# A change to a kernel

A Trainium2 kernel in raw Bass. Each change is traced through the code before it is run; then its result is given, and at the end why.

## The inputs

From the reference program:

~~~python
D_MODEL = 1024
BATCH = 1
SEQ = 1024
DEPTH = 2
MIX_WIDTH = D_MODEL
GROUP_WIDTH = MIX_WIDTH // 4
SSD_HEAD_DIM = 64
SSD_HEADS = GROUP_WIDTH // SSD_HEAD_DIM
SSD_N_GROUPS = 2
SSD_STATE = 128
SSD_CONV = 4
SSD_CHUNK = 128
SSD_XBC = GROUP_WIDTH + 2 * SSD_N_GROUPS * SSD_STATE
RET_HEAD_DIM = 64
RET_HEADS = GROUP_WIDTH // RET_HEAD_DIM
RET_CHUNK = 128
ROPE_BASE = 10000.0
LRU_BLOCKS = 4
LRU_BLOCK_DIM = GROUP_WIDTH // LRU_BLOCKS
LRU_CONV = 4
LRU_C = 8.0
GLA_HEADS = 4
GLA_VAL_DIM = GROUP_WIDTH // GLA_HEADS
GLA_KEY_DIM = GLA_VAL_DIM // 2
GLA_GATE_RANK = 16
GLA_GATE_NORM = 16.0
GLA_CHUNK = 64
D_FF = -(-8 * D_MODEL // (3 * 256)) * 256
DEEPNORM_ALPHA = (2 * DEPTH) ** 0.25
DEEPNORM_BETA = (8 * DEPTH) ** -0.25
EPS = 1e-5
IN_WIDTH = sum(IN_SPLITS)
kernel_name = 'hybrid_ssd_retnet_rglru_gla_deepnorm_adaln'
~~~

The reference program's inputs, by name, type and shape:

~~~text
x: float32 [1, 1024, 1024]
c: float32 [1, 1024]
positions: int32 [1, 1024]
w_ada: float32 [2, 1024, 6144]
b_ada: float32 [2, 6144]
w_in: float32 [2, 1024, 3348]
ssd_conv_w: float32 [2, 4, 768]
ssd_conv_b: float32 [2, 768]
ssd_dt_bias: float32 [2, 4]
ssd_a_log: float32 [2, 4]
ssd_d: float32 [2, 4]
ssd_norm_w: float32 [2, 256]
ret_norm_w: float32 [2, 256]
lru_conv_w: float32 [2, 4, 256]
lru_conv_b: float32 [2, 256]
lru_wa: float32 [2, 4, 64, 64]
lru_ba: float32 [2, 256]
lru_wx: float32 [2, 4, 64, 64]
lru_bx: float32 [2, 256]
lru_lambda: float32 [2, 256]
gla_wg2: float32 [2, 16, 128]
gla_bg: float32 [2, 128]
gla_norm_w: float32 [2, 256]
w_out: float32 [2, 1024, 1024]
ln1_w: float32 [2, 1024]
ln1_b: float32 [2, 1024]
ffn_w_up: float32 [2, 1024, 5632]
ffn_w_down: float32 [2, 2816, 1024]
ln2_w: float32 [2, 1024]
ln2_b: float32 [2, 1024]
~~~

## The kernel

This version passes the check below. Parts that the changes do not touch are left out, as marked.

~~~python
import math
from contextlib import ExitStack
import numpy as np
import concourse.bass as bass
import concourse.mybir as mybir
F32 = mybir.dt.float32
F32R = mybir.dt.float32r
I32 = mybir.dt.int32
ALU = mybir.AluOpType
ACT = mybir.ActivationFunctionType
P = 128
D = 1024
T = 1024
DEPTH = 2
KD = D // P
HALF = 512
# ... lines 17 to 20 left out
D_FF = 2816
NF = D_FF // P
PART = 6
# ... lines 24 to 30 left out
IN_SEGMENTS = [(COL_Z, 8), (COL_RET, 8), (COL_GLA_QKV, 4), (COL_GLA_R, 2), (COL_LRU_X, 2), (COL_LRU_GATE, 2)]
N_IN = sum(n for _, n in IN_SEGMENTS)
FULL_PARTS = NF // PART
LAST_PART = NF - FULL_PARTS * PART
N_TILES = N_IN + KD + 2 * NF + (FULL_PARTS + 1) * KD
ADA_PAIRS = 24
ROWS = {}
_n = 0
# ... lines 39 to 42 left out
    ROWS[_name] = (_n, _count)
    _n += _count
N_ROWS = _n
CONST = {}
_n = 0
# ... lines 48 to 146 left out
_n = 0
for _step in ORDER:
    UNIT[_step] = _n
    _n += UNITS_OF.get(_step[0], 0)
UNIT_OUT = _n
MISC = {}
_n = 0
# ... lines 154 to 168 stand in the diff
        self.sem = ctx.enter_context(nc.semaphore(name))
        self.name, self.layer, self.before, self.step = name, layer, before, step
        self.counted = 0
        Signal.all.append(self)
    def inc(self, instruction, times=1):
        self.counted += times
        instruction.then_inc(self.sem, self.step)
    def at(self, l, n):
        return l * (self.layer * self.step) + n * self.step + self.before * self.step
def build(nc, a, out):
    Signal.all = []
    ctx = ExitStack()
    with ctx:
        KB = 1024
# ... lines 183 to 188 left out
        def place(name, shape, dt=F32, at=None):
            if at is None:
                at = region(4 * int(np.prod(shape[1:])))
            return nc.alloc_sbuf_tensor_at(name, shape, dt, offset=at)
        op_hi = place("op_hi", [P, KD, T], F32R)
        op_lo = place("op_lo", [P, KD, T], F32R)
        ada_first = nc.alloc_sbuf_tensor_at("ada_first", [P, KD, 2 * D], F32, offset=place_at[0] - 64 * KB)
        w_raw = [place(f"w_raw{i}", [P, KD, P]) for i in range(2)]
        w_hi = [place(f"w_hi{i}", [P, KD, P], F32R) for i in range(2)]
        w_lo = [place(f"w_lo{i}", [P, KD, P], F32R) for i in range(2)]
        ada_raw = [place(f"ada_raw{i}", [P, 4, 256]) for i in range(2)]
        ada_sum = [place(f"ada_sum{i}", [P, 256]) for i in range(2)]
        X = region(32 * KB)
        Y = region(48 * KB)
        TMP = region(16 * KB)
        ax = place("ax", [P, KD, T], at=X)
        act_hi = place("act_hi", [P, PART, T], F32R, at=Y)
        act_lo = place("act_lo", [P, PART, T], F32R, at=Y + 24 * KB)
# ... lines 207 to 214 left out
        tmp = place("tmp", [P, 8, HALF], at=TMP)
# ... lines 216 to 226 left out
        par = place("par", [P, N_ROWS])
        par_rows = place("par_rows", [N_ROWS, P])
        b_ada = place("b_ada_columns", [P, DEPTH, 48])
# ... lines 230 to 235 stand in the diff
        lru_w = place("lru_w", [P, 2, 2, P])
        gate_w = place("gate_w", [16, P])
# ... lines 238 to 240 left out
        stat = place("stat", [P, 4, 32])
        te = place("te", [P, 8])
        ring = [ctx.enter_context(nc.psum_tensor(f"ring{i}", [P, HALF], F32)) for i in range(4)]
        core = [ctx.enter_context(nc.psum_tensor(f"core{i}", [P, HALF], F32)) for i in range(4)]
        residual = nc.dram_tensor("residual", (KD, P, T), F32, kind="Internal").ap()
        rotary = nc.dram_tensor("rotary", (2, P, T), F32, kind="Internal").ap()
        def signal(name, layer, before=0, step=1):
            return Signal(ctx, nc, name, layer, before, step)
# ... lines 249 to 257 left out
        split_done = signal("split_done", N_TILES)
        half_done = signal("half_done", N_TILES)
        tile_done = signal("tile_done", N_TILES, 2)
# ... lines 261 to 270 left out
        residual_loaded = signal("residual_loaded", 1, 0, 16)
        rotary_saved = signal("rotary_saved", 0, 1, 16)
# ... lines 273 to 280 stand in the diff
        conv_tanh = signal("conv_tanh", 6)
        small_copied = signal("small_copied", 2)
# ... lines 283 to 296 left out
        z_sq = signal("z_sq", 32)
        ln_dev = signal("ln_dev", 4)
        up_tanh = signal("up_tanh", 2 * NF)
        up_hi = signal("up_hi", 2 * NF)
        c_copied = signal("c_copied", 0, 1)
# ... lines 302 to 308 stand in the diff
        gla_final = signal("gla_final", 4)
        par_ready = signal("par_ready", 1)
# ... lines 311 to 333 left out
        sums_made = signal("sums_made", 32)
        ln_var = signal("ln_var", 4)
        ln_rstd = signal("ln_rstd", 4)
        ln_norm = signal("ln_norm", 32)
        up_act = signal("up_act", 2 * NF)
        up_lo = signal("up_lo", 2 * NF, 2)
        c_ready = signal("c_ready", 0, 1)
        mod_first = signal("mod_first", 0, 1)
# ... lines 342 to 345 left out
        ret_pre_done = signal("ret_pre_done", NCH)
        ret_b_done = signal("ret_b_done", NCH)
# ... lines 348 to 353 stand in the diff
            return const[rows, first:first + n]
        def col(name, i=0):
            first, _ = ROWS[name]
            return par[:, first + i:first + i + 1]
        ident, eps, one = cst("ident"), cst("eps"), cst("one")
        def chunk(c, n=CH):
            return slice(c * n, (c + 1) * n)
        def half_of(h):
            return slice(h * HALF, (h + 1) * HALF)
# ... lines 363 to 379 left out
        def _(sp):
# ... lines 381 to 393 left out
            sp.wait_ge(rotary_made.sem, 1)
            rotary_saved.inc(sp.dma_start(rotary.rearrange("a p t -> p a t"), angle[:, 2:4, :]))
            sp.wait_ge(rotary_saved.sem, 16)
            with sp.Fori(0, DEPTH) as l:
                def layer_of(name, at=None):
                    return a[name][bass.ds(l if at is None else at, 1)]
                def load_tile(slot, n, name, row0, rows, col0, times=1):
                    sp.wait_ge(raw_free[slot].sem, raw_free[slot].at(l, n))
# ... lines 402 to 404 left out
                def load_ada_pair(pair, layer, col0, times=1):
                    for q in range(2):
                        src = layer_of("w_ada", layer).rearrange("a m n -> (a m) n")[
                            512 * q:512 * q + 512, bass.ds(col0, 256)]
                        sp.wait_ge(ada_raw_free[q].sem, ada_raw_free[q].at(l, pair + (1 - q)))
                        ada_loaded[q].inc(sp.dma_start(ada_raw[q][:], src.rearrange("(k p) n -> p k n", p=P)), times)
                sp.wait_ge(ada_raw_free[0].sem, ada_raw_free[0].at(l, 0))
# ... lines 412 to 425 left out
                sp.wait_ge(zeroed.sem, 1)
                for m, name in enumerate(("lru_wa", "lru_wx")):
                    for k in range(4):
                        r = slice(64 * (k % 2), 64 * (k % 2) + 64)
# ... lines 430 to 436 stand in the diff
                def ada_source(pair):
                    return (None, 2048 + 256 * pair) if pair < 16 else ((l + 1) % DEPTH, 256 * (pair - 16))
                t = 0
                for first, count in IN_SEGMENTS:
# ... lines 441 to 467 left out
            for c in range(NCH):
                sp.wait_ge(out_copied.sem, 2 * c + 2)
                out_saved.inc(sp.dma_start(out[0, chunk(c), :], x_rows[:, c, :]))
            sp.wait_ge(out_saved.sem, 16 * NCH)
        @block.gpsimd
        def _(pool):
            zeroed.inc(pool.memset(lru_w[:], 0.0))
            for s in range(2):
                pool.sem_inc(raw_free[s].sem, 1)
                pool.sem_inc(ada_raw_free[s].sem, 1)
            pool.wait_ge(c_ready.sem, 1)
            with pool.Fori(0, DEPTH) as l:
                def split(slot, tile, rows, times=1):
# ... lines 481 to 484 left out
                    split_done.inc(pool.drain(), times)
                def sum_ada(pair, times):
                    raw = ada_raw[0]
                    pool.wait_ge(ada_loaded[0].sem, ada_loaded[0].at(l, pair + 1))
# ... lines 489 to 492 left out
                    pool.wait_ge(ada_sum_used.sem, ada_sum_used.at(l, pair))
                    ada_raw_free[0].inc(pool.tensor_tensor(ada_sum[0][:], raw[:, 0, :], raw[:, 1, :], ALU.add), times)
                    ada_summed[0].inc(pool.drain(), times)
                pool.wait_ge(small_loaded.sem, small_loaded.at(l, 2))
                pool.wait_ge(tile_done.sem, tile_done.at(l, 0))
# ... lines 498 to 500 left out
                pool.sem_inc(pool_passed.sem, 1)
# ... lines 502 to 530 left out
        def _(pe):
            pe.sem_inc(tile_done.sem, 2)
            pe.sem_inc(ada_sum_used.sem, 1)
            def transpose(out_, in_):
                return pe.transpose(out_, in_, ident[0:in_.shape[0], 0:in_.shape[0]])
# ... lines 536 to 542 left out
            for n in range(3, 19):
                h, k = divmod(n - 3, KD)
                if n >= 4:
                    pe.wait_ge(bank_free[n % 4].sem, n // 4)
# ... lines 547 to 552 left out
            pe.wait_ge(bank_free[3].sem, 19 // 4)
# ... lines 554 to 561 left out
            with pe.Fori(0, DEPTH) as l:
                def enter(unit4, bank):
                    pe.wait_ge(bank_free[bank].sem, bank_free[bank].at(l, unit4))
                    return ring[bank]
# ... lines 566 to 568 left out
                def large(ps, slot, rows, hi, lo):
                    for k in range(rows):
                        pe.matmul(ps[:], w_hi[slot][:, k, :], hi(k), start=(k == 0), stop=False)
                        pe.matmul(ps[:], w_hi[slot][:, k, :], lo(k), start=False, stop=False)
                        last = pe.matmul(ps[:], w_lo[slot][:, k, :], hi(k), start=False, stop=(k == rows - 1))
                    return last
                def operand(h):
                    return (lambda k: op_hi[:, k, half_of(h)]), (lambda k: op_lo[:, k, half_of(h)])
                for step in ORDER:
                    kind, n = step[0], (step[1] if len(step) > 1 else 0)
                    if kind == "params":
                        pe.wait_ge(rows_loaded.sem, rows_loaded.at(l, 15))
                        ps = bank_of(step)
                        unit_done.inc(transpose(ps[:, 0:N_ROWS], par_rows[:]))
                    elif kind == "small":
                        if n == 0:
                            pe.wait_ge(small_split.sem, small_split.at(l, 1))
# ... lines 586 to 592 stand in the diff
                            last = pe.matmul(ps[:], w_l, hi(k), start=False, stop=(k == KD - 1))
                        unit_done.inc(last)
                    elif kind == "proj":
                        h = step[2]
                        if h == 0:
                            pe.wait_ge(split_done.sem, split_done.at(l, n + 1))
# ... lines 599 to 776 left out
                    elif kind == "lru":
                        pe.wait_ge(lru_xr.sem, lru_xr.at(l, n + 1))
                        u = 0
                        for h in range(2):
                            for m in range(2):
                                ps = bank_of(step, u)
# ... lines 783 to 830 stand in the diff
                        for s in range(2):
                            pe.wait_ge(split_done.sem, split_done.at(l, (i + t2) * 2 + (s + 1)))
                            for h in range(2):
                                ps = enter(i + unit4, 2 * s + h)
                                last = large(ps, s, size, lambda k: act_hi[:, k, half_of(h)],
                                             lambda k: act_lo[:, k, half_of(h)])
                                (tile_done if h else half_done).inc(last, times * KD // 2)
                u4, t2 = UNIT_FFN // 4, (N_IN + KD) // 2
                with pe.Fori(0, FULL_PARTS) as part:
                    ffn_part(part * (PART + 4) + u4, part * (PART + 4) + t2, PART, FULL_PARTS)
                    ffn_down(part * (PART + 4) + (u4 + PART), part * (PART + 4) + (t2 + PART), PART,
# ... lines 842 to 850 stand in the diff
                for i in range(4):
                    last = transpose(ring[n % 4][:, chunk(i)], ax[:, 4 * g + i, chunk(c)])
                unit_done.inc(last, 0)
        @block.scalar
        def _(act):
            def f(out_, in_, func, **k):
                return act.activation(out_, in_, func, **k)
            act.wait_ge(c_copied.sem, 1)
            c_tanh.inc(f(c_col[:, 1, :], c_col[:, 0, :], ACT.Tanh, scale=0.5), 1)
            for n in range(3, 19):
# ... lines 861 to 871 stand in the diff
                def products(step, i=0):
                    u = UNIT[step] + i
                    if step[0] == "proj":
                        wait(tile_done if step[2] else half_done, step[1] + 1)
                    else:
                        wait(unit_done, MISC[step] + i + 1)
# ... lines 878 to 907 stand in the diff
                        lam = col("lru_lambda")
                        act.drain()
                        first = ROWS["lru_lambda"][0]
                        lam = par[:, first:first + 2]
# ... lines 912 to 1032 left out
                    elif kind == "y_split":
                        h, k = divmod(n, KD)
                        if k == 0:
                            wait(tile_done if h else half_done, N_IN)
# ... lines 1037 to 1041 left out
                            wait(gla_final, 2 * h + k - 5)
                        if n == 8:
# ... lines 1044 to 1074 stand in the diff
                            act.wait_ge((tile_done if h else half_done).sem,
                                        (tile_done if h else half_done).at(l, (i + t2) * 2 + 1))
                            act.wait_ge(up_lo.sem, up_lo.at(l, (i + f0) * 2 + (h - 1)))
                            up_tanh.inc(f(tmp[:, h, :], ring[2 * h][:], ACT.Tanh, scale=0.5), times * size)
# ... lines 1079 to 1084 left out
                t2 = (N_IN + KD) // 2
                with act.Fori(0, FULL_PARTS) as part:
                    ffn_part(part * (PART + 4) + t2, part * PART, PART, FULL_PARTS)
                    with act.Fori(0, KD // 2) as i:
                        for s in range(2):
                            n2 = i + part * (PART + 4) + (t2 + PART)
# ... lines 1091 to 1097 stand in the diff
                f(x_rows[:, c, half_of(g)], ring[n % 4][:], ACT.Copy, scale=1 / ALPHA)
                bank_free[n % 4].inc(act.drain(), 0)
                out_copied.inc(act.drain(), 0)
        @block.vector
        def _(dve):
            def tt(out_, a_, b_, op):
                return dve.tensor_tensor(out_, a_, b_, op)
            def ts(out_, a_, s0, s1, op0, op1=ALU.bypass):
                return dve.tensor_scalar(out_, a_, s0, s1, op0, op1) if s1 is not None else \
                    dve.tensor_scalar(out_, a_, s0, None, op0)
            def stt(out_, a_, s, b_, op0, op1):
                return dve.scalar_tensor_tensor(out=out_, in0=a_, scalar=s, in1=b_, op0=op0, op1=op1)
# ... lines 1110 to 1127 left out
            dve.sem_inc(up_lo.sem, 2)
            dve.wait_ge(unit_done.sem, 1)
            bank_free[0].inc(dve.tensor_copy(c_col[:, 0, :], ring[0][:, 0:KD]), 0)
            c_copied.inc(dve.drain(), 1)
            for l in range(DEPTH):
                dve.wait_ge(unit_done.sem, 2 + l)
# ... lines 1134 to 1158 left out
            rotary_made.inc(ts(angle[:, 2, :], angle[:, 2, :], -2.0, 1.0, ALU.mult, ALU.add), 0)
            dve.wait_ge(unit_done.sem, UNITS_0)
# ... lines 1161 to 1166 stand in the diff
                def products(step, i=0):
                    u = UNIT[step] + i
                    if step[0] == "proj":
                        wait(tile_done if step[2] else half_done, step[1] + 1)
                    elif step[0] == "ada":
                        wait(ada_sum_used, step[1] + 1)
                    else:
                        wait(unit_done, MISC[step] + i + 1)
# ... lines 1175 to 1188 stand in the diff
                        dve.drain()
                        last = stt(out_[:, s:T], in_[:, 0:T - s], weight(s), out_[:, s:T], ALU.mult, ALU.add)
                    return last
                gate_n = 0
                for step in ORDER:
                    kind, n = step[0], (step[1] if len(step) > 1 else 0)
                    if kind == "params":
# ... lines 1196 to 1213 left out
                        first = ROWS["lru_bx"][0]
# ... lines 1215 to 1241 left out
                    elif kind == "ada":
                        ps = products(step)
                        to, first = (mod, 2 * n) if n < 16 else (mod_next, 2 * n - 32)
                        free(step, tt(to[:, first:first + 2], ps[:, 0:2], b_mod[:, 2 * n:2 * n + 2], ALU.add))
                        if n == ADA_PAIRS - 1:
                            dve.drain()
                            ts(mod[:, 16:24], mod[:, 16:24], 1.0, 1 / ALPHA, ALU.add, ALU.mult)
# ... lines 1249 to 1254 stand in the diff
                            gate_n += 1
                            wait(gate_tanh, gate_n)
                            o = y[:, gate_slot[n], half_of(h)]
                            free(step, stt(o, o, 1.0, ring[UNIT[step] % 4][:], ALU.add, ALU.mult))
# ... lines 1259 to 1483 left out
                    elif kind == "y_split":
                        h, k = divmod(n, KD)
                        wait(y_hi, n + 1)
                        y_lo.inc(tt(op_lo[:, k, half_of(h)], y[:, k, half_of(h)],
                                    op_hi[:, k, half_of(h)].bitcast(F32), ALU.subtract))
                def add_products(d, h, bank, signal, tile, gate):
# ... lines 1490 to 1546 stand in the diff
                            n = (i + f0) * 2 + (h + 1)
                            dve.wait_ge(up_tanh.sem, up_tanh.at(l, n))
                            bank_free[2 * h].inc(stt(tmp[:, 2 + h, :], tmp[:, h, :], 1.0, ring[2 * h][:],
                                                     ALU.add, ALU.mult), times * size)
                            done = tile_done if h else half_done
                            dve.drain()
                            dve.wait_ge(done.sem, done.at(l, (i + t2) * 2 + 2))
                            bank_free[2 * h + 1].inc(tt(tmp[:, 4 + h, :], tmp[:, 2 + h, :], ring[2 * h + 1][:],
                                                        ALU.mult), times * size)
                            up_act.inc(dve.drain(), times * size)
                            dve.wait_ge(up_hi.sem, up_hi.at(l, n))
                            hidden = lambda t: t[:, bass.ds(i, 1), half_of(h)].rearrange("p a t -> p (a t)")
                            up_lo.inc(tt(hidden(act_lo), tmp[:, 4 + h, :], hidden(act_hi).bitcast(F32),
                                         ALU.subtract), times * size)
# ... lines 1561 to 1566 stand in the diff
                            bank_free[bank].inc(add_products(
                                d, h, bank, tile_done if h else half_done,
# ... lines 1569 to 1575 stand in the diff
        "ssd_d", "ssd_norm_w", "ret_norm_w", "lru_conv_w", "lru_conv_b", "lru_wa", "lru_ba", "lru_wx", "lru_bx",
        "lru_lambda", "gla_wg2", "gla_bg", "gla_norm_w", "w_out", "ln1_w", "ln1_b", "ffn_w_up", "ffn_w_down",
        "ln2_w", "ln2_b"]
def kernel(**inputs):
# ... lines 1580 to 1584 left out
    arrays, args = {}, {}
    for name in _INS + ["const"]:
        v = constants() if name == "const" else _np.ascontiguousarray(inputs[name])
        arrays[f"in_{name}"] = v
        args[name] = nc.dram_tensor(f"in_{name}", v.shape, _mybir.dt.from_np(v.dtype), kind="ExternalInput").ap()
# ... lines 1590 to 1593 left out
~~~

## The check

Each version is built for the chip and then run in the instruction-level simulator with its race detector on. The run must end, and the outputs must be finite and agree with the reference within bounds. A version can fail by a data race, a semaphore race, a deadlock, NaN or inf, wrong values, a read of memory that it has not written, or a refusal by the build. The simulator fills memory that was never written with NaN and refuses most reads of bytes that still belong to an earlier tile. The race detector takes semaphore waits and drains, with what follows from them, as order. Queue order serves between TensorE's matmuls and transposes, except in the row-tile case below; on another engine it does not order a compute instruction's write after an earlier compute instruction's read, whatever the distance. It also counts as data races, when nothing orders them, two engines on one PSUM bank and 32-partition quadrant, reads included; two matmuls from different row tiles of one tiling mode into one bank and quadrant; and two Pool instructions in which different Q7 cores both read or both write the same 16 partitions, the cores being counted from each operand's start partition. A wait on an engine's compute instruction covers its earlier compute instructions. Most reads of SBUF or PSUM bytes last written under another tensor's name are refused, padding included.

## Change 1, to the kernel above

~~~diff
--- before.py
+++ after.py
@@ -154,15 +154,12 @@
 for _step in ORDER:
     MISC[_step] = _n
     _n += 0 if _step[0] in ("proj", "ada") else UNITS_OF.get(_step[0], 0)
-MISC_LN1 = _n
-MISC_LN2 = MISC_LN1 + 8
-N_MISC = MISC_LN2 + 8
-UNIT_LN1 = UNIT_OUT + 2 * KD
-UNIT_FFN = UNIT_LN1 + 8
-UNIT_LN2 = UNIT_FFN + 4 * NF + 2 * KD * (FULL_PARTS + 1)
-UNITS = UNIT_LN2 + 8
+N_MISC = _n
+UNIT_FFN = UNIT_OUT + 2 * KD
+UNITS = UNIT_FFN + 4 * NF + 2 * KD * (FULL_PARTS + 1)
 UNITS_0 = 20
-assert UNIT_FFN % 4 == 0 and UNIT_LN2 % 4 == 0 and UNITS % 4 == 0 and UNITS_0 % 4 == 0
+assert UNIT_FFN % 4 == 0 and UNITS % 4 == 0 and UNITS_0 % 4 == 0
+NORM_UNITS = [divmod(i, 2) for i in range(2 * KD - 4)] + [(KD - 2, 0), (KD - 1, 0), (KD - 2, 1), (KD - 1, 1)]
 class Signal:
     all = []
     def __init__(self, ctx, nc, name, layer, before=0, step=1):
@@ -230,6 +227,7 @@
         b_ada_rows = place("b_ada_rows", [48, DEPTH, P])
         mod = place("mod", [P, 32])
         mod_next = place("mod_next", [P, 16])
+        fold = place("fold", [P, 4, KD])
         b_mod = place("b_mod", [P, 48])
         c_rows = place("c_rows", [KD, P])
         c_col = place("c_col", [P, 2, KD])
@@ -273,8 +271,8 @@
         rotary_loaded = signal("rotary_loaded", 1, 0, 16)
         bank_free = [signal(f"bank_free{i}", UNITS // 4, UNITS_0 // 4) for i in range(4)]
         unit_done = signal("unit_done", N_MISC, UNITS_0)
-        ax_ready = signal("ax_ready", 16, 16)
-        h_value = signal("h_value", 32)
+        ax_half1 = signal("ax_half1", 2, 1)
+        h_value = signal("h_value", 32, 16)
         y_hi = signal("y_hi", 16)
         gate_tanh = signal("gate_tanh", 12)
         raw_copied = signal("raw_copied", 36)
@@ -302,7 +300,8 @@
         c_tanh = signal("c_tanh", 0, 1)
         angle_sin = signal("angle_sin", 0, 1)
         out_copied = signal("out_copied", 0, 16)
-        h_lo = signal("h_lo", 32)
+        ax_half0 = signal("ax_half0", 2, 1)
+        h_lo = signal("h_lo", 32, 16)
         y_lo = signal("y_lo", 16)
         y_final = signal("y_final", 2)
         lru_final = signal("lru_final", 4)
@@ -348,6 +347,8 @@
         gla_pre_done = signal("gla_pre_done", NCH)
         gla_b_done = signal("gla_b_done", NCH)
         gla_c_done = signal("gla_c_done", NCH)
+        ln_summed = signal("ln_summed", 4)
+        ln_spread = signal("ln_spread", 4)
         out_saved = signal("out_saved", 0, 8, 16)
         def cst(name, rows=slice(None)):
             first, n = CONST[name]
@@ -430,7 +431,8 @@
                         lru_w_loaded.inc(sp.dma_start(lru_w[r, m, k // 2, r],
                                                       layer_of(name).rearrange("a k i j -> (a k) i j")[k]))
                 lru_w_loaded.inc(sp.dma_start(gate_w[:], layer_of("gla_wg2").rearrange("a r n -> (a r) n")))
-                sp.wait_ge(ax_ready.sem, ax_ready.at(l, 0))
+                sp.wait_ge(ax_half0.sem, ax_half0.at(l, 0))
+                sp.wait_ge(ax_half1.sem, ax_half1.at(l, 0))
                 residual_saved.inc(sp.dma_start(residual.rearrange("k p t -> p k t"), ax[:]))
                 sp.wait_ge(tile_done.sem, tile_done.at(l, 0))
                 rotary_loaded.inc(sp.dma_start(cos_sin[:], rotary.rearrange("a p t -> p a t")))
@@ -586,7 +588,7 @@
                         ps = bank_of(step)
                         hi, lo = operand(n)
                         for k in range(KD):
-                            pe.wait_ge(h_lo.sem, h_lo.at(l, 8 * n + k + 1))
+                            pe.wait_ge(h_lo.sem, h_lo.at(l, 8 * n + k - 15))
                             w_h, w_l = (t[:, k * 48:k * 48 + P] for t in (small_hi, small_lo))
                             pe.matmul(ps[:], w_h, hi(k), start=(k == 0), stop=False)
                             pe.matmul(ps[:], w_h, lo(k), start=False, stop=False)
@@ -783,48 +785,62 @@
                                 unit_done.inc(pe.matmul(ps[:], lru_w[:, m, n, :], gb[:, 2 + n, half_of(h)],
                                                         start=True, stop=True))
                                 u += 1
-                with pe.Fori(0, KD // 2) as i:
-                    for s in range(2):
-                        pe.wait_ge(split_done.sem, split_done.at(l, i * 2 + (N_IN + s + 1)))
-                        for h in range(2):
-                            u = UNIT_OUT + 2 * s + h
-                            ps = enter(i + u // 4, u % 4)
-                            hi, lo = operand(h)
-                            for k in range(KD):
-                                pe.wait_ge(y_lo.sem, y_lo.at(l, 8 * h + k + 1))
-                                pe.matmul(ps[:], w_hi[s][:, k, :], hi(k), start=(k == 0), stop=False)
-                                pe.matmul(ps[:], w_hi[s][:, k, :], lo(k), start=False, stop=False)
-                                last = pe.matmul(ps[:], w_lo[s][:, k, :], hi(k), start=False, stop=(k == KD - 1))
-                            (tile_done if h else half_done).inc(last, KD // 2)
-                def layer_norm(which, unit):
-                    for h in range(2):
-                        pe.wait_ge(sums_made.sem, sums_made.at(l, 16 * which + 15 + h))
-                        for q in range(2):
-                            ps = enter((unit + q) // 4, (unit + q) % 4)
-                            for c in range(4):
-                                last = pe.matmul(ps[:, c:c + 1], tmp[:, 2 * q + h, chunk(c)], one, start=True, stop=True)
-                            unit_done.inc(last)
-                        pe.wait_ge(ln_rstd.sem, ln_rstd.at(l, 2 * which + h + 1))
-                        for q in range(2):
-                            ps = enter((unit + 2 + q) // 4, (unit + 2 + q) % 4)
-                            for c in range(4):
-                                last = transpose(ps[:, chunk(c)], stat[:, q, c:c + 1].to_broadcast([P, P]))
-                            unit_done.inc(last)
-                        unit += 4
-                layer_norm(0, UNIT_LN1)
+                def ln_sums(which, h):
+                    pe.wait_ge(sums_made.sem, sums_made.at(l, 16 * which + (16 if h else 14)))
+                    for q in range(2):
+                        for c in range(4):
+                            last = pe.matmul(core[2 * h][:, 4 * q + c:4 * q + c + 1], tmp[:, 2 * q + h, chunk(c)], one,
+                                             start=True, stop=True)
+                    ln_summed.inc(last)
+                def ln_wide(which, h):
+                    pe.wait_ge(ln_rstd.sem, ln_rstd.at(l, 2 * which + h + 1))
+                    for q in range(2):
+                        for c in range(4):
+                            last = transpose(core[2 * h + q][:, chunk(c)],
+                                             stat[:, 2 * h + q, c:c + 1].to_broadcast([P, P]))
+                    ln_spread.inc(last)
+                def before_norm(which, pair, unit4, tile2, rows, hi, lo, ready):
+                    last_pair = isinstance(pair, int)
+                    for d, h in (NORM_UNITS[-4:] if last_pair else NORM_UNITS[:4]):
+                        s, i = d % 2, (NORM_UNITS.index((d, h)) % 4)
+                        if h == 0:
+                            pe.wait_ge(split_done.sem, split_done.at(l, tile2 * 2 + (s + 1)))
+                        if (d, h) == (KD - 1, 1):
+                            ln_sums(which, 0)
+                        ps = enter(unit4, i)
+                        for k in range(rows):
+                            ready(h, k)
+                            pe.matmul(ps[:], w_hi[s][:, k, :], hi(h, k), start=(k == 0), stop=False)
+                            pe.matmul(ps[:], w_hi[s][:, k, :], lo(h, k), start=False, stop=False)
+                            last = pe.matmul(ps[:], w_lo[s][:, k, :], hi(h, k), start=False, stop=(k == rows - 1))
+                        (tile_done if h else half_done).inc(last, 1 if last_pair else KD // 2 - 1)
+                    if last_pair:
+                        ln_wide(which, 0)
+                        ln_sums(which, 1)
+                        ln_wide(which, 1)
+                def projection_and_norm(which, unit4, tile2, rows, hi, lo, ready):
+                    with pe.Fori(0, KD // 2 - 1) as i:
+                        before_norm(which, i, i + unit4, i + tile2, rows, hi, lo, ready)
+                    n = KD // 2 - 1
+                    before_norm(which, n, n + unit4, n + tile2, rows, hi, lo, ready)
+                projection_and_norm(0, UNIT_OUT // 4, N_IN // 2, KD,
+                                    lambda h, k: op_hi[:, k, half_of(h)], lambda h, k: op_lo[:, k, half_of(h)],
+                                    lambda h, k: pe.wait_ge(y_lo.sem, y_lo.at(l, 8 * h + k + 1)))
                 def ffn_part(unit4, t2, size, times):
                     with pe.Fori(0, size) as i:
                         for h in range(2):
-                            hi, lo = operand(h)
                             for s in range(2):
                                 if h == 0:
                                     pe.wait_ge(split_done.sem, split_done.at(l, (i + t2) * 2 + (s + 1)))
-                                if h == 0 and s == 0:
-                                    pe.wait_ge(h_lo.sem, h_lo.at(l, 24))
-                                if h == 1 and s == 0:
-                                    pe.wait_ge(h_lo.sem, h_lo.at(l, 32))
                                 ps = enter(i + unit4, 2 * h + s)
-                                (tile_done if h else half_done).inc(large(ps, s, KD, hi, lo), times * size)
+                                for k in range(KD):
+                                    if s == 0:
+                                        pe.wait_ge(h_lo.sem, h_lo.at(l, 8 * h + k + 1))
+                                    hi, lo = op_hi[:, k, half_of(h)], op_lo[:, k, half_of(h)]
+                                    pe.matmul(ps[:], w_hi[s][:, k, :], hi, start=(k == 0), stop=False)
+                                    pe.matmul(ps[:], w_hi[s][:, k, :], lo, start=False, stop=False)
+                                    last = pe.matmul(ps[:], w_lo[s][:, k, :], hi, start=False, stop=(k == KD - 1))
+                                (tile_done if h else half_done).inc(last, times * size)
                 def ffn_down(unit4, t2, size, lo_count, times):
                     with pe.Fori(0, KD // 2) as i:
                         pe.wait_ge(up_lo.sem, lo_count)
@@ -842,9 +858,11 @@
                              up_lo.at(l, (part + 1) * (2 * PART)), FULL_PARTS)
                 done = FULL_PARTS * (PART + 4)
                 ffn_part(u4 + done, t2 + done, LAST_PART, 1)
-                ffn_down(u4 + done + LAST_PART, t2 + done + LAST_PART, LAST_PART, up_lo.at(l, 2 * NF), 1)
-                layer_norm(1, UNIT_LN2)
-            pe.wait_ge(ax_ready.sem, ax_ready.at(DEPTH, 0))
+                projection_and_norm(1, u4 + done + LAST_PART, t2 + done + LAST_PART, LAST_PART,
+                                    lambda h, k: act_hi[:, k, half_of(h)], lambda h, k: act_lo[:, k, half_of(h)],
+                                    lambda h, k: pe.wait_ge(up_lo.sem, up_lo.at(l, 2 * NF)) if k == 0 else None)
+            pe.wait_ge(ax_half0.sem, ax_half0.at(DEPTH, 0))
+            pe.wait_ge(ax_half1.sem, ax_half1.at(DEPTH, 0))
             for n in range(2 * NCH):
                 c, g = divmod(n, 2)
                 pe.wait_ge(bank_free[n % 4].sem, bank_free[n % 4].at(DEPTH, n // 4))
@@ -861,11 +879,19 @@
                 h, k = divmod(n - 3, KD)
                 act.wait_ge(unit_done.sem, n + 1)
                 bank_free[n % 4].inc(f(ax[:, k, half_of(h)], ring[n % 4][:], ACT.Copy, scale=ALPHA), 0)
-            act.sem_inc(ax_ready.sem, 15)
-            act.drain().then_inc(ax_ready.sem, 1)
+            ax_half1.inc(act.drain(), 0)
             act.wait_ge(angle_ready.sem, 1)
             f(angle[:, 2, :], angle[:, 0, :], ACT.Sin, scale=0.5)
             angle_sin.inc(f(angle[:, 3, :], angle[:, 0, :], ACT.Sin), 0)
+            act.wait_ge(mod_first.sem, 1)
+            for n in range(2 * KD):
+                h, k = divmod(n, KD)
+                if n >= 2:
+                    act.wait_ge(h_lo.sem, n - 1)
+                args = dict(scale=mod_next[:, 8 + k:9 + k], bias=mod_next[:, k:k + 1])
+                f(tmp[:, 6 + n % 2, :], ax[:, k, half_of(h)], ACT.Identity, **args)
+                f(op_hi[:, k, half_of(h)], ax[:, k, half_of(h)], ACT.Identity, **args)
+                h_value.inc(act.drain(), 0)
             with act.Fori(0, DEPTH) as l:
                 def wait(signal, n):
                     act.wait_ge(signal.sem, signal.at(l, n))
@@ -878,30 +904,18 @@
                     return ring[u % 4]
                 def free(step, instruction, i=0):
                     bank_free[(UNIT[step] + i) % 4].inc(instruction)
-                def split_h(first, scale, shift):
-                    for h in range(2):
-                        for k in range(KD):
-                            n = 8 * h + k
-                            if n >= 2:
-                                wait(h_lo, first + n - 1)
-                            args = dict(scale=scale[:, k:k + 1], bias=shift[:, k:k + 1])
-                            f(tmp[:, 6 + n % 2, :], ax[:, k, half_of(h)], ACT.Identity, **args)
-                            f(op_hi[:, k, half_of(h)], ax[:, k, half_of(h)], ACT.Identity, **args)
-                            h_value.inc(act.drain())
                 def weight_hi(tile, slot, n, times=1):
                     act.wait_ge(raw_loaded[slot].sem, raw_loaded[slot].at(l, n + 1))
                     act.wait_ge(tile_done.sem, tile_done.at(l, tile - 1))
                     w_hi_made.inc(f(w_hi[slot][:], w_raw[slot][:], ACT.Copy), times)
                 for s in range(2):
                     weight_hi(s, s, 0)
-                act.wait_ge(mod_first.sem, 1)
-                wait(ax_ready, 0)
-                split_h(0, mod_next[:, 8:16], mod_next[:, 0:8])
                 copied = 0
                 for step in ORDER:
                     kind, n = step[0], (step[1] if len(step) > 1 else 0)
                     if kind == "params":
                         ps = products(step)
+                        wait(ax_half0, 0)
                         free(step, f(par[:], ps[:, 0:N_ROWS], ACT.Copy))
                         wait(heads_loaded, 3)
                         f(head_par[:, 0:4], head_par[:, 0:4], ACT.Exp)
@@ -1044,31 +1058,46 @@
                             wait(gla_final, 4)
                             residual_loaded.inc(act.dma_start(ax[:], residual.rearrange("k p t -> p k t")))
                         y_hi.inc(f(op_hi[:, k, half_of(h)], y[:, k, half_of(h)], ACT.Copy))
-                def layer_norm(which, weight, bias, tile0, slot0):
-                    for i in range(16):
-                        d, h = divmod(i, 2)
-                        if h == 1 and (which == 0 or d < KD - 2):
-                            tile = tile0 + d + 2
-                            weight_hi(tile, d % 2, slot0 + d // 2 + 1)
+                def layer_norm(which, tile0, slot0):
+                    def next_weight(d):
+                        if which == 0 or d < KD - 2:
+                            weight_hi(tile0 + d + 2, d % 2, slot0 + d // 2 + 1)
+                    def deviation(h):
+                        wait(ln_var, 2 * which + h + 1)
+                        s_ = stat[:, 2 * h + 1, 0:4]
+                        ln_dev.inc(f(s_, s_, ACT.Sqrt, bias=eps))
+                    for i, (d, h) in enumerate(NORM_UNITS):
+                        if h == 1 and i < 12:
+                            next_weight(d)
                         wait(z_made, 16 * which + i + 1)
                         if i >= 2:
                             wait(sums_made, 16 * which + i - 1)
                         z_sq.inc(f(tmp[:, 4 + i % 2, :], ax[:, d, half_of(h)], ACT.Square))
-                    for h in range(2):
-                        wait(ln_var, 2 * which + h + 1)
-                        ln_dev.inc(f(stat[:, 1, 0:4], stat[:, 1, 0:4], ACT.Sqrt, bias=eps))
-                        for k in range(KD):
-                            wait(ln_norm, 16 * which + 8 * h + k + 1)
-                            last = f(ax[:, k, half_of(h)], ax[:, k, half_of(h)], ACT.Identity,
-                                     scale=weight[:, k:k + 1], bias=bias[:, k:k + 1])
-                            if which:
-                                ax_ready.inc(last)
-                def rows(name):
-                    first, count = ROWS[name]
-                    return par[:, first:first + count]
-                layer_norm(0, rows("ln1_w"), rows("ln1_b"), N_IN, N_IN // 2)
-                act.drain()
-                split_h(16, mod[:, 16:24], mod[:, 8:16])
+                        if i == 13:
+                            f(te[:, 0:1], eps, ACT.Sqrt)
+                        if i == 14:
+                            deviation(0)
+                            next_weight(KD - 2)
+                    next_weight(KD - 1)
+                    def split_h(h, ks):
+                        for k in ks:
+                            n = 16 * which + 8 * h + k
+                            wait(ln_norm, n + 1)
+                            wait(h_lo, n - 1)
+                            args = dict(scale=fold[:, 2 * which, k:k + 1], bias=fold[:, 2 * which + 1, k:k + 1])
+                            f(tmp[:, 6 + n % 2, :], ax[:, k, half_of(h)], ACT.Identity, **args)
+                            f(op_hi[:, k, half_of(h)], ax[:, k, half_of(h)], ACT.Identity, **args)
+                            h_value.inc(act.drain())
+                    split_h(0, range(2))
+                    deviation(1)
+                    split_h(0, range(2, KD))
+                    split_h(1, range(KD))
+                    first = ROWS["ln2_w" if which else "ln1_w"][0]
+                    for k in range(KD):
+                        last = f(ax[:, k, half_of(1)], ax[:, k, half_of(1)], ACT.Identity,
+                                 scale=par[:, first + k:first + k + 1], bias=par[:, first + KD + k:first + KD + k + 1])
+                    ax_half1.inc(act.drain())
+                layer_norm(0, N_IN, N_IN // 2)
                 def ffn_part(t2, f0, size, times):
                     with act.Fori(0, size) as i:
                         for h in range(2):
@@ -1091,7 +1120,7 @@
                             weight_hi(n2 * 2 + (2 + s), s, n2 + 1, FULL_PARTS * KD // 2)
                 ffn_part(t2 + FULL_PARTS * (PART + 4), FULL_PARTS * PART, LAST_PART, 1)
                 t2 += FULL_PARTS * (PART + 4) + LAST_PART
-                layer_norm(1, rows("ln2_w"), rows("ln2_b"), 2 * t2, t2)
+                layer_norm(1, 2 * t2, t2)
             for n in range(2 * NCH):
                 c, g = divmod(n, 2)
                 act.wait_ge(unit_done.sem, unit_done.at(DEPTH, n + 1))
@@ -1161,6 +1190,12 @@
             bank_free[3].inc(tt(mod_next[:], ring[3][:, 0:16], b_ada[:, 0, 0:16], ALU.add), 0)
             dve.drain()
             mod_first.inc(ts(mod_next[:, 8:16], mod_next[:, 8:16], 1.0, 1 / ALPHA, ALU.add, ALU.mult), 0)
+            dve.sem_inc(ax_half0.sem, 1)
+            for n in range(2 * KD):
+                h, k = divmod(n, KD)
+                dve.wait_ge(h_value.sem, n + 1)
+                h_lo.inc(tt(op_lo[:, k, half_of(h)], tmp[:, 6 + n % 2, :],
+                            op_hi[:, k, half_of(h)].bitcast(F32), ALU.subtract), 0)
             with dve.Fori(0, DEPTH) as l:
                 def wait(signal, n):
                     dve.wait_ge(signal.sem, signal.at(l, n))
@@ -1175,14 +1210,6 @@
                     return ring[u % 4]
                 def free(step, instruction, i=0):
                     bank_free[(UNIT[step] + i) % 4].inc(instruction)
-                def split_h(first):
-                    for h in range(2):
-                        for k in range(KD):
-                            n = 8 * h + k
-                            wait(h_value, first + n + 1)
-                            h_lo.inc(tt(op_lo[:, k, half_of(h)], tmp[:, 6 + n % 2, :],
-                                        op_hi[:, k, half_of(h)].bitcast(F32), ALU.subtract))
-                split_h(0)
                 def convolve(out_, in_, weight, bias):
                     ts(out_, in_, weight(0), bias, ALU.mult, ALU.add)
                     for s in range(1, 4):
@@ -1249,6 +1276,13 @@
                             ts(mod_next[:, 8:16], mod_next[:, 8:16], 1.0, 1 / ALPHA, ALU.add, ALU.mult)
                             ts(mod[:, 24:32], mod[:, 24:32], 0.5, None, ALU.mult)
                             dve.drain()
+                            for q, (scale, shift) in enumerate(((mod[:, 16:24], mod[:, 8:16]),
+                                                                (mod_next[:, 8:16], mod_next[:, 0:8]))):
+                                first = ROWS["ln2_w" if q else "ln1_w"][0]
+                                tt(fold[:, 2 * q, :], par[:, first:first + KD], scale, ALU.mult)
+                                tt(fold[:, 2 * q + 1, :], par[:, first + KD:first + 2 * KD], scale, ALU.mult)
+                                dve.drain()
+                                tt(fold[:, 2 * q + 1, :], fold[:, 2 * q + 1, :], shift, ALU.add)
                     elif kind == "proj":
                         h = step[2]
                         if n in silu_tiles:
@@ -1490,57 +1524,76 @@
                     dve.wait_ge(signal.sem, signal.at(l, tile))
                     o = ax[:, d, half_of(h)]
                     return stt(o, ring[bank][:], gate[:, d:d + 1], o, ALU.mult, ALU.add)
-                def layer_norm(which, unit, misc, bank0, tile0, gate):
+                def layer_norm(which, tile0, gate):
                     def add_square(i):
-                        d, h = divmod(i, 2)
+                        d, h = NORM_UNITS[i]
                         wait(z_sq, 16 * which + i + 1)
                         q = tmp[:, 2 + h, :]
                         if d == 0:
                             sums_made.inc(dve.tensor_copy(q, tmp[:, 4 + i % 2, :]))
                         else:
                             sums_made.inc(tt(q, q, tmp[:, 4 + i % 2, :], ALU.add))
-                    for i in range(16):
-                        d, h = divmod(i, 2)
-                        bank = (bank0 + i) % 4
-                        bank_free[bank].inc(add_products(d, h, bank, tile_done if h else half_done, tile0 + d + 1, gate))
+                    def statistics(h):
+                        wait(ln_summed, 2 * which + h + 1)
+                        ts(stat[:, 2 * h, 0:4], core[2 * h][:, 0:4], 1 / D, None, ALU.mult)
+                        dve.drain()
+                        tt(stat[:, 2 * h, 4:8], stat[:, 2 * h, 0:4], stat[:, 2 * h, 0:4], ALU.mult)
+                        dve.drain()
+                        stt(stat[:, 2 * h + 1, 0:4], core[2 * h][:, 4:8], 1 / D, stat[:, 2 * h, 4:8],
+                            ALU.mult, ALU.subtract)
+                        ln_var.inc(dve.drain())
+                    def reciprocal(h):
+                        wait(ln_dev, 2 * which + h + 1)
+                        ln_rstd.inc(dve.reciprocal(stat[:, 2 * h + 1, 0:4], stat[:, 2 * h + 1, 0:4]))
+                    def lo(n):
+                        h, k = divmod(n, KD)
+                        wait(h_value, 16 * which + n + 1)
+                        h_lo.inc(tt(op_lo[:, k, half_of(h)], tmp[:, 6 + n % 2, :],
+                                    op_hi[:, k, half_of(h)].bitcast(F32), ALU.subtract))
+                    def normalise(h, ks):
+                        for k in ks:
+                            if k == 0:
+                                wait(ln_spread, 2 * which + h + 1)
+                            o = ax[:, k, half_of(h)]
+                            tt(o, o, core[2 * h][:], ALU.subtract)
+                            if 8 * h + k >= 2:
+                                lo(8 * h + k - 2)
+                            dve.drain()
+                            tt(o, o, core[2 * h + 1][:], ALU.mult)
+                            ln_norm.inc(dve.drain())
+                    for i, (d, h) in enumerate(NORM_UNITS):
+                        bank_free[i % 4].inc(add_products(d, h, i % 4, tile_done if h else half_done,
+                                                          tile0 + d + 1, gate))
                         z_made.inc(dve.drain())
                         o = tmp[:, h, :]
                         if d == 0:
                             dve.tensor_copy(o, ax[:, d, half_of(h)])
                         else:
                             tt(o, o, ax[:, d, half_of(h)], ALU.add)
+                        if i == 15:
+                            normalise(0, range(1))
                         if i:
                             add_square(i - 1)
+                        if i == 14:
+                            statistics(0)
+                            reciprocal(0)
+                    dve.drain()
                     add_square(15)
-                    for h in range(2):
-                        wait(unit_done, misc + 1)
-                        ps = ring[unit % 4]
-                        bank_free[unit % 4].inc(ts(stat[:, 0, 0:4], ps[:, 0:4], 1 / D, None, ALU.mult))
-                        dve.drain()
-                        tt(stat[:, 2, 0:4], stat[:, 0, 0:4], stat[:, 0, 0:4], ALU.mult)
-                        dve.drain()
-                        wait(unit_done, misc + 2)
-                        ps = ring[(unit + 1) % 4]
-                        bank_free[(unit + 1) % 4].inc(stt(stat[:, 1, 0:4], ps[:, 0:4], 1 / D, stat[:, 2, 0:4],
-                                                          ALU.mult, ALU.subtract))
-                        ln_var.inc(dve.drain())
-                        wait(ln_dev, 2 * which + h + 1)
-                        ln_rstd.inc(dve.reciprocal(stat[:, 1, 0:4], stat[:, 1, 0:4]))
-                        wait(unit_done, misc + 4)
-                        mean, rstd = ring[(unit + 2) % 4], ring[(unit + 3) % 4]
-                        for k in range(KD):
-                            o = ax[:, k, half_of(h)]
-                            last = tt(o, o, mean[:], ALU.subtract)
-                            if k == KD - 1:
-                                bank_free[(unit + 2) % 4].inc(last)
-                            dve.drain()
-                            tt(o, o, rstd[:], ALU.mult)
-                            ln_norm.inc(dve.drain())
-                        bank_free[(unit + 3) % 4].inc(dve.drain())
-                        unit, misc = unit + 4, misc + 4
+                    normalise(0, range(1, 2))
+                    statistics(1)
+                    normalise(0, range(2, 4))
+                    reciprocal(1)
+                    normalise(0, range(4, KD))
+                    normalise(1, range(KD))
+                    lo(14)
+                    lo(15)
+                    first = ROWS["ln2_w" if which else "ln1_w"][0]
+                    for k in range(KD):
+                        ts(ax[:, k, half_of(0)], ax[:, k, half_of(0)], par[:, first + k:first + k + 1],
+                           par[:, first + KD + k:first + KD + k + 1], ALU.mult, ALU.add)
+                    ax_half0.inc(dve.drain())
                 dve.wait_ge(residual_loaded.sem, residual_loaded.at(l, 1))
-                layer_norm(0, UNIT_LN1, MISC_LN1, UNIT_OUT % 4, N_IN, mod[:, 0:8])
-                split_h(16)
+                layer_norm(0, N_IN, mod[:, 0:8])
                 def ffn_part(t2, f0, size, times):
                     with dve.Fori(0, size) as i:
                         for h in range(2):
@@ -1561,6 +1614,7 @@
                 t2 = (N_IN + KD) // 2
                 with dve.Fori(0, FULL_PARTS) as part:
                     ffn_part(part * (PART + 4) + t2, part * PART, PART, FULL_PARTS)
+                    dve.wait_ge(ax_half1.sem, ax_half1.at(l, 1))
                     for d in range(KD):
                         for h in range(2):
                             bank = (2 * d + h) % 4
@@ -1569,7 +1623,7 @@
                                 (part * (PART + 4) + (t2 + PART)) * 2 + (d + 1), mod[:, 24:32]), FULL_PARTS)
                 t2 += FULL_PARTS * (PART + 4)
                 ffn_part(t2, FULL_PARTS * PART, LAST_PART, 1)
-                layer_norm(1, UNIT_LN2, MISC_LN2, 0, 2 * (t2 + LAST_PART), mod[:, 24:32])
+                layer_norm(1, 2 * (t2 + LAST_PART), mod[:, 24:32])
         wrong = [(s.name, s.layer, s.counted) for s in Signal.all if s.layer and s.layer != s.counted]
         assert not wrong, wrong
 _INS = ["x", "c", "positions", "w_ada", "b_ada", "w_in", "ssd_conv_w", "ssd_conv_b", "ssd_dt_bias", "ssd_a_log",
~~~

### Trace

1. Hunks in order.
 - Unit constants: 16 layer-norm units leave `UNITS` and `N_MISC`; `NORM_UNITS` is new.
 - `fold` [P,4,8] F32 is added (128 bytes a partition).
 - Signals: `ax_ready` becomes `ax_half0` and `ax_half1`; `h_value` and `h_lo` get `before=16`; `ln_summed` and `ln_spread` are new.
 - SP waits on both halves. PE `small` thresholds shift.
 - PE out-projection and final down-projection become `before_norm`, with statistics in `core` banks. FFN-up waits per k.
 - ACT: first split moves to the prologue; `layer_norm` is interleaved and splits through `fold`; the affine covers half 1 only.
 - DVE: prologue low parts, `fold`, new `layer_norm`, half 0 affine, a wait on `ax_half1`.

2. Ring counts. `UNIT_FFN = UNIT_OUT + 16`, and the assert makes both multiples of 4. `NORM_UNITS` is (0,0),(0,1)...(5,1), then (6,0),(7,0),(6,1),(7,1). PE takes banks 0..3 from `NORM_UNITS.index((d, h)) % 4`: the first four give 0,1,2,3 and the last four (indices 12..15) give 0,1,2,3. DVE frees `bank_free[i % 4]` in the same order, so each bank gets four frees per norm. PE's loop runs 3 trips at `times` 3, plus one last pair: `tile_done` 2*3+2 = 8, `half_done` 8. The removed 8 units per norm are exactly the 16 dropped from `unit_done` and the four per bank. This balances.

3. Other counters. `h_lo` per norm: 14 inside `normalise` plus `lo(14)` and `lo(15)`, so 32 per layer. `ln_norm` 32, `sums_made` 32, `ln_summed` 4, `ln_spread` 4, and two of each half signal. The new prologue increments use times 0, or for `ax_half0` a bare `sem_inc`, and match `before` of 16 or 1. For `small`, `h_lo.at(l, 8*n+k-15)` is 32l+8n+k+1: 1..16 in layer 0 and 33..48 in layer 1, the latter being the `which=1` values of layer 0. The count assertion holds.

4. Can the prologue split overwrite live data? `ada_first` aliases `op_hi` and `op_lo` (64 KiB). ACT waits `mod_first`, which DVE raises after `dve.wait_ge(unit_done.sem, UNITS_0)`, after PE's product from `ada_first`. DVE's `op_lo` writes come later still. `act.drain()` orders `ax`, and `mod_next` is complete at `mod_first`. `tmp[:, 6 + n % 2, :]` is reused only after `h_lo` n-1. One order is lost: formerly `weight_hi`'s `raw_loaded` stood before the split, and SP loads only after `rotary_saved`. It matters only if `angle` lies in TMP; its placement is left out, so nothing is concluded from it.

5. Trip of the norm, i = 0, 1, 2. DVE adds the product into `ax`, drains, raises `z_made`, copies or adds into `tmp[:, h]`. ACT squares into `tmp[:, 4+i%2]` after `sums_made` i-1. `add_square` waits `z_sq`. At i=1 ACT makes weight tile0+2 after `tile_done` tile0+1, so slot 0 is free.

6. Does the reordered tail skip a drain? i=12 and 13 both use `tmp[:, 0]`; the drain of i=13 separates them. `add_square(12)` runs in i=13 and `add_square(13)` in i=14, with i=14's drain between. `tmp[:, 1]` at 14 and 15 likewise. `add_square(14)` and `add_square(15)` share `tmp[:, 3]`, and the added `dve.drain()` stands between them.

7. Tail deadlock check. PE runs (6,0),(7,0),(6,1), then waits `sums_made` 14, which DVE gives at i=14 after unit (6,1). DVE's `statistics(0)` waits `ln_summed` 1; PE's next product needs only bank 3, freed at i=11. ACT reaches `deviation(0)` after its square of i=14, so `reciprocal(0)` proceeds. PE issues (7,1) and `ln_wide(0)`; DVE at i=15 takes (7,1), then `ln_spread` 1. ACT's `next_weight(6)` waits `tile_done` tile0+7, met by (6,1). Then `sums_made` 16 releases `ln_sums(1)`. `statistics(1)` precedes `reciprocal(1)`, and ACT answers with `deviation(1)` after splits 0 and 1, whose inputs DVE has already published. The chain runs to its end.

8. Split pipelining: DVE normalising k=2 calls `lo(0)`, needing `h_value` 1, which ACT gives after `ln_norm` 1. k=4 calls `lo(2)`, for which ACT needs `ln_norm` 3 and `h_lo` 1, both earlier, and `deviation(1)`, already answered. At half 1, k=0 calls `lo(6)`. No cycle appears.

9. `core` banks: half 0 uses 0 and 1, half 1 uses 2 and 3. Sums go to columns 0..7 of `core[2*h]`; DVE reads them after `ln_summed`, and `ln_wide` overwrites after `ln_rstd`. While DVE normalises from banks 0 and 1, PE touches only 2 and 3. Single-column groups each finish with start and stop, so the bit clearing of a whole bank, which the Trainium skill's PSUM page describes, spoils no data. Next-layer attention follows `small`, whose last wait is the `h_lo` of `lo(15)`, after all core reads. Rows of `stat` are separate per half.

10. In-place affine. DVE rewrites `ax` half 0 after `lo(15)` has waited the last `h_value`, so ACT's reads are over. ACT rewrites half 1 after its own drain. FFN accumulation by DVE into half 1 waits `ax_half1.at(l, 1)`; half 0 is DVE's own, drained. ACT's next write of `par` waits `ax_half0`, closing DVE's read of the affine columns. SP and the final PE transposes wait on both halves.

11. `fold`: old result was (n*w+b)*scale+shift; the new pair is w*scale and b*scale+shift, the same. The mod scalings are drained first, and the bias product is drained before the shift is added. `which=1` uses `mod_next`, the next layer's values. The rows assume the bias follows its weight by 8; lines 39 to 42 are left out. ACT's read follows `ln_norm`, and the next rewrite follows the last `h_value`.

12. Operand reuse. ACT overwrites `op_hi` only after `ln_norm`, which follows `ln_spread`, issued after PE's last projection product. FFN-up half 0 may run while half 1 is being split: disjoint bytes, and each k waits its own `h_lo`; slot 1 follows slot 0. Up-tanh overwrites `tmp` 0 and 1 after `ln_spread`, so PE's sums are read. The dummy `te` write at i=13 follows `z_made`; other users of `te` are left out. The last FFN part keeps `up_lo.at(l, 2 * NF)` at k=0 of every unit.

13. Weighing: no failure follows from the printed lines. The riskiest new access is the prologue's write of `tmp` and `op_hi`; `act.wait_ge(mod_first.sem, 1)` closes `op_hi`, while hidden placement leaves residual doubt for `tmp`. The forecast is that the check will be passed.

Verdict before the run: it passes the check (chance of passing: 74 in 100).

### Result

The version passed the check.

## Why change 1 passed

A near version failed with a data race:

~~~text
RaceCondition: Single-core race (core 0)
READ(tmp_73) without proper synchronization with prior op WRITE(tmp_73) which is DVE instruction #678, but this READ is only synchronized with DVE instructions through #677.
Prior Instruction I-12526 : DVE TensorTensor wait:S[z_sq]>=R[DVE_tmp_12523] out=[dt.float32@tmp_73_set+1536:[[4096, 128], [1, 512]]] in=[dt.float32@tmp_73_set+1536:[[4096, 128], [1, 512]], dt.float32@tmp_73_set+2048:[[4096, 128], [1, 512]]] op=AluOpType.add  update:S[sums_made]++1
[cut]
~~~

From that version to this one:

~~~diff
--- before.py
+++ after.py
@@ -916,4 +916,5 @@
                     if kind == "params":
                         ps = products(step)
+                        wait(ax_half0, 0)
                         free(step, f(par[:], ps[:, 0:N_ROWS], ACT.Copy))
                         wait(heads_loaded, 3)
@@ -1577,4 +1578,5 @@
                             statistics(0)
                             reciprocal(0)
+                    dve.drain()
                     add_square(15)
                     normalise(0, range(1, 2))
~~~

The easiest place to break was the tail of the DVE norm. `NORM_UNITS` ends with (6,1),(7,1), so `add_square(14)` and `add_square(15)` both do `tt(q, q, tmp[:, 4 + i % 2, :], ALU.add)` with `q = tmp[:, 3, :]`. At i = 15 the drains of `z_made` and `normalise(0, range(1))` come before `add_square(14)`, and in the near version no drain or other DVE operation separates it from `add_square(15)`. The latter's `z_sq` wait does not help: ACT's square of i = 15 waits only for `sums_made` 14, which is `add_square(13)`, and for the `z_made` of i = 15, raised before `add_square(14)`.

The added `dve.drain()` is the only order between the two. Without it, the near version was refused. The prior write in the message, a TensorTensor on `tmp` at +1536 (row 3) with +2048 (row 4), updating `sums_made`, is `add_square(14)`. The message does not name the reading instruction; it is likely `add_square(15)`, synchronized only through #677.

The message states the rule: a read needs synchronization with the prior write. The Trainium skill's Vector engine page supports it on trn2: without a semaphore or an intervening op, a same-engine read after write can see stale data, despite the automatic pipeline flush. The chip effect here is not run.

The trace in hindsight. The forecast was right. Step 6 decided it: it found that `add_square(14)` and `add_square(15)` share `tmp[:, 3]` and named the explicit `dve.drain()` between them, the very line whose absence failed in the near version. It did not check that the `z_sq` wait falls one short, which makes the drain necessary. Steps 4, 11 and 12 touched left-out lines: the placement of `angle`, the order of the parameter rows and other users of `te`. The pass settles these doubts for the simulator only.

To carry over. When the order of accumulation units changes so that two consecutive DVE updates hit the same row, check for a drain or a wait that covers the first update itself; a handshake through another engine may cover only the update before it.
